# A change to a kernel

A Trainium2 kernel in Tile. Each change is traced through the code before it is run; then its result is given, and at the end why.

## The inputs

From the reference program:

~~~python
D_MODEL = 1024
BATCH = 1
SEQ = 1024
DEPTH = 1
ATT_HEADS = 16
ATT_HEAD_DIM = 64
KV_LATENT = 128
IDX_HEADS = 8
IDX_DIM = 64
TOPK_MAX = 256
Q_BLOCK = 128
REL_BUCKETS = 32
REL_MAX_DIST = 128
SSM_INNER = 2 * D_MODEL
SSM_HEAD_DIM = 64
SSM_HEADS = SSM_INNER // SSM_HEAD_DIM
SSM_GROUPS = 4
SSM_HEADS_PER_GROUP = SSM_HEADS // SSM_GROUPS
SSM_STATE = 128
SSM_CONV = 4
SSM_CHUNK = 128
SSM_XBC = SSM_INNER + 2 * SSM_GROUPS * SSM_STATE
FFN_DIM = 2816
FFN_CONV = 3
EPS = 1e-6
IN_SPLITS = (
    ATT_HEADS * ATT_HEAD_DIM,
    KV_LATENT,
    IDX_HEADS * IDX_DIM,
    IDX_DIM,
    IDX_HEADS,
    SSM_INNER,
    SSM_XBC,
    SSM_HEADS,
    D_MODEL,
    D_MODEL,
)
IN_COLS = sum(IN_SPLITS)
MEM_TOKENS = 256
ROPE_THETA = 10000.0
RMS_EPS = 1e-6
NEG_INF = -1e30
MLA_HEADS = 8
Q_LORA = 256
KV_LORA = 128
MLA_NOPE = 64
MLA_ROPE = 32
MLA_QK = MLA_NOPE + MLA_ROPE
MLA_V = 64
MLA_W = MLA_HEADS * MLA_V
DIFF_HEADS = 4
DIFF_D = 32
DIFF_V = 2 * DIFF_D
MEM_HEADS = 4
def setup_inputs(seed=0):
    out = dict(first_inputs(seed))
    for name, value in second_inputs(seed + 1).items():
        if name != "x":
            out[name + "_2"] = value
    return out
def setup_inputs(seed=0):
    import zlib
    import numpy as np
    out = dict(_drawn_inputs(seed))
    spreads = {}
    factors = {'kv_norm': 5.002,
     'conv_ssm_b': 6.474,
     'conv_ffn_b': 7.479,
     'norm_g_2': 8.0,
     'mla_q_norm_g_2': 8.0,
     'mla_kv_norm_g_2': 8.0,
     'mla_qn_g_2': 8.0,
     'mla_kn_g_2': 8.0,
     'diff_qn_g_2': 8.0,
     'diff_kn_g_2': 8.0,
     'diff_lambda_2': 3.97,
     'diff_subln_g_2': 8.0,
     'mem_norm_g_2': 8.0,
     'mem_qn_g_2': 8.0,
     'mem_kn_g_2': 8.0}
    for name, (base, spread) in spreads.items():
        noise = np.random.default_rng([zlib.crc32(name.encode()), seed]).standard_normal(out[name].shape)
        drawn = base * np.exp(spread * noise) if base else spread * noise
        out[name] = __import__('jax').numpy.asarray(drawn.astype(out[name].dtype))
    for name, factor in factors.items():
        out[name] = (out[name] * factor).astype(out[name].dtype)
    return out
~~~

## The kernel

This version passes the check below. Parts that the changes do not touch are left out, as marked.

~~~python
import math
import numpy as np
import concourse.bacc as bacc
import concourse.bass as bass
import concourse.tile as tile
from concourse import mybir
F32 = mybir.dt.float32
F32R = mybir.dt.float32r
BF16 = mybir.dt.bfloat16
F16 = mybir.dt.float16
I32 = mybir.dt.int32
AF = mybir.ActivationFunctionType
ALU = mybir.AluOpType
AX = mybir.AxisListType
PSUM = bass.MemoryType.PSUM
DRAM = bass.MemoryType.DRAM
S = 1024
NB = 8
NEG = -1e30
TOPK = 256
EPS = 1e-6
# ... lines 22 to 106 left out
class Build:
    def __init__(self, nc, tc, I, out, dbg=None, stop=None):
        self.nc, self.tc, self.I, self.out = nc, tc, I, out
        self.dbg = dbg or (lambda *a: None)
        self.stop = stop
    def slab(self, name, dt=F32, shape=(128, 1024)):
        return self.sp.tile(list(shape), dt, name=name, tag="slab")
    def t4(self, name, dt=F32, shape=(128, 1024)):
        return self.tp.tile(list(shape), dt, name=name, tag="t4")
    def t2(self, name, dt=F32, shape=(128, 512)):
        return self.tp.tile(list(shape), dt, name=name, tag="t2")
    def sm(self, name, n, dt=F32):
        return self.mp.tile([128, n], dt, name=name, tag=f"m{n}", bufs=2 if n >= 128 else 8)
    def acc(self, name="acc"):
        return self.pa.tile([128, 1024], F32, name=name, tag="acc")
    def b1(self, name="b1"):
        return self.pb.tile([128, 512], F32, name=name, tag="b1")
    def tt(self, o, a, b, op):
        return self.nc.vector.tensor_tensor(o, a, b, op)
    def ts(self, o, a, s1, op0, s2=None, op1=None):
        if op1 is None:
            return self.nc.vector.tensor_scalar(o, a, s1, None, op0)
        return self.nc.vector.tensor_scalar(o, a, s1, s2, op0, op1)
    def stt(self, o, a, s, b, op0, op1):
        return self.nc.vector.scalar_tensor_tensor(out=o, in0=a, scalar=s, in1=b, op0=op0, op1=op1)
    def act(self, o, a, fn, **k):
        return self.nc.scalar.activation(o, a, fn, **k)
    def split(self, src, hi, lo):
        self.nc.scalar.copy(hi, src)
        self.tt(lo, src, hi.bitcast(F32), ALU.subtract)
# ... lines 137 to 144 left out
    def mm(self, out, l, r, start, stop):
        self.nc.tensor.matmul(out, l, r, start=start, stop=stop)
# ... lines 147 to 163 left out
        for _ in range(3):
# ... lines 165 to 167 left out
    def stats(self, tiles, gains=None):
        out = [self.b1("st") for _ in range(2)]
        ssum, n = None, len(tiles)
        for k, t in enumerate(tiles):
            sq = self.t4("sq")
            self.act(sq, t, AF.Square, **({} if gains is None else dict(scale=gains[:, k:k + 1])))
            if ssum is None:
                ssum = sq
            elif k < n - 1:
                self.tt(ssum, ssum, sq, ALU.add)
        for b in range(NB):
            bs = slice(b * 128, b * 128 + 128)
            for i, x in enumerate((ssum, sq)):
                self.mm(out[b // 4][:, (b % 4) * 128:(b % 4) * 128 + 128], x[:, bs], self.ones, i == 0, i == 1)
        return out
    def mean(self, v, st, cnt, add=EPS):
        for i, ps in enumerate(st):
            self.ts(v[:, 4 * i:4 * i + 4], ps.rearrange("p (b x) -> p b x", x=128)[:, :, 0], 1.0 / cnt, ALU.mult, add, ALU.add)
    def row_bcast(self, r, nblk=NB):
        dg = self.t4("dg")
        d3 = dg.rearrange("p (b x) -> p b x", x=128)
        self.tt(d3[:, :nblk, :], self.ident.unsqueeze(1).to_broadcast([128, nblk, 128]),
                r.unsqueeze(2).to_broadcast([128, nblk, 128]), ALU.mult)
        out = []
        for t in range(0, nblk * 128, 512):
            m = min(512, nblk * 128 - t)
            ps = self.b1("rb")
            self.mm(ps[:, :m], self.ones, dg[:, t:t + m], True, True)
            out.append(ps)
        return out
    def scale_rows(self, dst, src, g, rb):
        for i, ps in enumerate(rb):
            self.stt(dst[:, i * 512:i * 512 + 512], src[:, i * 512:i * 512 + 512], g, ps, ALU.mult, ALU.mult)
    def norm_T(self, tiles, cnt=1024.0):
        v, r = self.sm("ms", 8), self.sm("rinv", 8)
        self.mean(v, self.stats(tiles), cnt)
        self.rsqrt(r, v, 8)
        return self.row_bcast(r)
    def run(self):
        nc, tc, I = self.nc, self.tc, self.I
        with tc.tile_pool(name="const", bufs=1) as self.cp, \
                tc.tile_pool(name="wts", bufs=2) as self.wp, \
                tc.tile_pool(name="slabs", bufs=self.NSLAB) as self.sp, \
                tc.tile_pool(name="t4p", bufs=5) as self.tp4, \
                tc.tile_pool(name="t2p", bufs=6) as self.tp2, \
                tc.tile_pool(name="small", bufs=3) as self.mp, \
                tc.tile_pool(name="dram", bufs=1, space=DRAM) as self.dp, \
                tc.tile_pool(name="pacc", bufs=2, space=PSUM) as self.pa, \
                tc.tile_pool(name="pb1", bufs=4, space=PSUM) as self.pb:
            self.load_consts()
            with tc.tile_pool(name="ph1", bufs=1) as self.cp:
                att = self.block1()
            if att is None:
                return
            with tc.tile_pool(name="ph2", bufs=1) as self.cp:
                self.consts2()
                with tc.tile_pool(name="ph1b", bufs=2) as self.fp:
                    self.ffn(att)
# ... lines 226 to 232 stand in the diff
    def t2(self, name, dt=F32, shape=(128, 512)):
        return self.tp2.tile(list(shape), dt, name=name, tag="t2")
    def cload(self, name, src, shape, dt=F32):
        t = self.cp.tile(list(shape), dt, name=name)
        self.nc.sync.dma_start(t, src)
        return t
    def load_consts(self):
        I, nc = self.I, self.nc
        with self.tc.high_priority():
            cm = self.cload("cm", I["c_mats"], (128, 7, 128))
        self.ident, self.ones, self.tri = cm[:, 0, :], cm[:, 1, :], cm[:, 2, :]
        self.sel127, self.cdiag, self.bones, self.flip = cm[:, 3, :], cm[:, 4, :], cm[:, 5, :], cm[:, 6, :]
        nm = self.cload("norms", I["norms"], (128, 56))
        self.g_mix, self.g_ffn, self.g_fin, self.g_2, self.g_mem, self.g_ssm = (
            nm[:, 0:8], nm[:, 8:16], nm[:, 16:24], nm[:, 24:32], nm[:, 32:40], nm[:, 40:56])
# ... lines 248 to 252 left out
    def block1(self):
        nc, tc, I = self.nc, self.tc, self.I
        xt = []
        with tc.high_priority():
# ... lines 257 to 269 left out
        hs, hf = [], []
# ... lines 271 to 302 left out
        ps = self.acc("ctp")
# ... lines 304 to 311 left out
        self.gD = {k: self.dp.tile([8, 128, 1024], F32, name=k + "D") for k in ("w_ga", "w_gs")}
        fill = [("w_ga", t) for t in range(8)] + [("w_gs", t) for t in range(8)]
# ... lines 314 to 321 left out
        sc = {}
# ... lines 323 to 346 left out
        mk = self.topk(sc)
# ... lines 348 to 381 left out
    def ffn(self, att):
        nc, I = self.nc, self.I
# ... lines 384 to 389 left out
        for t in range(8):
            a = self.dense(I["w_ao"][t], ah)
            th, ms = self.t4("gal"), self.t4("msl")
# ... lines 393 to 419 left out
        for gn in FFN_GROUPS:
            ac = []
            for t in range(t0, t0 + gn):
# ... lines 423 to 435 left out
                p = (self.slab("fah", F32R), self.slab("fal", F32R) if t >= t0 + 2 else
                     self.fp.tile([128, 1024], F32R, name="fal", tag="fx"))
# ... lines 438 to 443 left out
        self.x2 = x1
        for t in range(8):
            self.dbg(f"x2_{t}", x1[t])
    def spill_split(self, dram, t, a, scale=1.0):
        hi, lo = self.t4("sph", F32R), self.t4("spl", F32R)
        self.act(hi, a, AF.Copy, scale=scale)
# ... lines 450 to 457 left out
    def ssm_scalars(self, dtr, dtb, alog):
        nc = self.nc
        P = self.cp
        def T(n):
            return P.tile([128, 8, 32], F32, name=n)
# ... lines 463 to 467 left out
        self.act(e, e, AF.Exp, scale=-1.0)
# ... lines 469 to 482 left out
        ps = self.b1("acm")
# ... lines 484 to 514 left out
        self.act(o, a, AF.Identity, scale=w[:, j, 3:4], bias=self.cb[:, j:j + 1])
# ... lines 516 to 518 left out
        self.act(th, o, AF.Tanh, scale=0.5)
        self.stt(o, th, 1.0, o, ALU.add, ALU.mult)
        return o
    def ssm_group(self, g, hs):
        nc, I = self.nc, self.I
# ... lines 524 to 530 left out
        for c in range(NB):
# ... lines 532 to 535 left out
            s3 = sg.rearrange("p (h l) -> p h l", h=8)
# ... lines 537 to 590 left out
        sq = []
# ... lines 592 to 604 left out
    def topk(self, sc):
# ... lines 606 to 608 left out
        M = self.cp
        def T(n, dt=F32):
            return M.tile([128, 6], dt, name=n)
# ... lines 612 to 614 left out
        def count(i, b, scalar, op):
            nc.vector.tensor_scalar(jk[:, :nn[b]], sc[b][:, :nn[b]], scalar, 0.0, op, ALU.add,
                                    accum_out=cnt[:, i:i + 1])
# ... lines 618 to 636 left out
        mk = {}
# ... lines 638 to 645 left out
        for i, b in enumerate(bs):
# ... lines 647 to 655 left out
            mk[b] = m
            self.dbg(f"mk{b}", m)
        return mk
    def near_bias(self):
        nc, I = self.nc, self.I
        rbt = self.cp.tile([32, 16], F32, name="relb")
        nc.sync.dma_start(rbt, I["rel_bias"])
        oh = self.t2("oh")
        nc.sync.dma_start(oh[:32, :384], I["c_onehot"])
        ps = self.b1("rbp")
        self.mm(ps[:16, :384], rbt, oh[:32, :384], True, True)
        rs = self.t2("rbs")
        nc.scalar.copy(rs[:16, :256], ps[:16, :256])
        nc.vector.memset(rs[:16, 256:384], NEG)
        d = self.dp.tile([16, 384], F32, name="rbD")
        nc.sync.dma_start(d, rs[:16, :384])
        nearD = self.dp.tile([16, 128, 256], F32, name="nearD")
        for i in range(4):
            rv = self.t4("nearv")
            nc.sync.dma_start(rv, bass.AP(tensor=d.tensor, offset=d.offset + i * 4 * 384,
                                          ap=[[1, 128], [384, 4], [1, 256]]))
            t = self.t4("near")
            for e in range(2):
                ps = self.b1("nearp")
                self.mm(ps, self.flip, rv[:, e * 512:e * 512 + 512], True, True)
# ... lines 681 to 695 stand in the diff
        nc.sync.dma_start(ct, cTD)
        cT = (self.slab("cTh", F32R), self.slab("cTl", F32R))
        self.split(ct, *cT)
        att = [None] * 8
        sums = [None] * 8
        st = {}
        def values(hq):
            wvh, wvl = self.load_w(I["wuv"][:, hq * 256:hq * 256 + 256], 256)
            vs = []
            for s in range(4):
                ps = self.b1("vps")
                for b in range(2):
                    bs = slice((2 * s + b) * 128, (2 * s + b) * 128 + 128)
                    for i, (x, y) in enumerate(((cT[0], wvh), (cT[1], wvh), (cT[0], wvl))):
                        self.mm(ps[:, b * 256:b * 256 + 256], x[:, bs], y[:, :256], i == 0, i == 2)
                v = self.slab("vst", F32R, (128, 2, 4, 2, 64))
                self.vsplit(v, ps.rearrange("p (b h d) -> p b h d", b=2, h=4))
                vs.append(v)
            return vs
        def head(h):
            if h % 4 == 0:
                st["v"] = values(h // 4)
            if h % 2 == 0:
                st["w"] = self.load_w(I["wuk"][:, h * 128:h * 128 + 256], 256)
                sums[h // 2] = self.sm("sums1", 16)
# ... lines 721 to 723 left out
            for i, (w, c) in enumerate(((wkh, cT[0]), (wkh, cT[1]), (wkl, cT[0]))):
                for t in range(2):
                    self.mm(ps[:, t * 512:t * 512 + 512], w[:, (h % 2) * 128:(h % 2) * 128 + 128],
                            c[:, t * 512:t * 512 + 512], i == 0, i == 2)
            K = (self.slab("kkh", F32R), self.slab("kkl", F32R))
            self.split(ps, *K)
# ... lines 730 to 774 stand in the diff
        if r is None:
            r = self.sm("rsums", 16)
            nc.vector.reciprocal(r, sums)
        R = self.t4("Rb")
        nc.scalar.copy(R.rearrange("p (a d) -> p a d", d=64), r.unsqueeze(2).to_broadcast([128, 16, 64]))
        for hf in range(2):
            rb = self.b1("Rt")
            for b in range(4):
                nc.tensor.transpose(rb[:, b * 128:b * 128 + 128], R[:, (4 * hf + b) * 128:(4 * hf + b) * 128 + 128], self.ident)
            self.tt(A[:, hf * 512:hf * 512 + 512], A[:, hf * 512:hf * 512 + 512], rb, ALU.mult)
    def consts2(self):
        nc, I = self.nc, self.I
        gr = self.cload("g_rows", bcast(I["g_rows"], 128, [[1, 384]]), (128, 384))
        self.g_mq, self.g_mk = gr[:, 0:96], gr[:, 96:192]
        self.g_dq, self.g_dk = gr[:, 192:224], gr[:, 224:256]
# ... lines 790 to 793 left out
        self.ident_r = self.cp.tile([128, 128], F32R, name="ident_r")
        nc.scalar.copy(self.ident_r, self.ident)
        self.cmask = self.cp.tile([128, 1024], BF16, name="cmask")
        nc.vector.memset(self.cmask[:, :896], 0.0)
        self.ts(self.cmask[:, 896:], self.cdiag, 1.0, ALU.mult)
        pos = self.cload("pos", I["pos"], (128, 8), I32)
        inv = self.cload("inv", I["c_inv"], (128, 16))
        pf = self.cp.tile([128, 8], F32, name="posf")
# ... lines 802 to 805 left out
        self.ts(k, an, 1.0 / (2 * math.pi), ALU.mult, 12582912.0, ALU.add)
        self.ts(k, k, -12582912.0, ALU.add)
        c1 = 6.28125
        c2 = float(np.float32(np.round((2 * math.pi - c1) * 2 ** 22) / 2 ** 22))
        c3 = 2 * math.pi - c1 - c2
        self.stt(r, k, -c1, an, ALU.mult, ALU.add)
        self.stt(r, k, -c2, r, ALU.mult, ALU.add)
        self.stt(r, k, -c3, r, ALU.mult, ALU.add)
        self.ts(r, r, 3.1415925, ALU.min, -3.1415925, ALU.max)
        self.sin = self.cp.tile([128, 8, 16], F32, name="sinT")
        self.cos = self.cp.tile([128, 8, 16], F32, name="cosT")
        self.act(self.sin, r, AF.Sin)
        self.act(k, r, AF.Abs)
        self.ts(k, k, -1.0, ALU.mult, math.pi / 2, ALU.add)
        self.act(self.cos, k, AF.Sin)
        lv = self.t2("lamv", F32, (128, 4, 32))
        nc.sync.dma_start(lv, bcast(I["lam_v"], 128, [[32, 4], [1, 32]]))
        l4 = lv.rearrange("p (a b) d -> p a b d", b=2)
        pr = self.t2("lamp", F32, (128, 2, 32))
        self.tt(pr, l4[:, :, 0, :], l4[:, :, 1, :], ALU.mult)
        ls = self.sm("lams", 2)
        nc.vector.tensor_reduce(ls, pr, AX.X, ALU.add)
        self.act(ls, ls, AF.Exp)
        self.nlam = self.cp.tile([128, 1], F32, name="nlam")
        self.tt(self.nlam, ls[:, 1:2], ls[:, 0:1], ALU.subtract)
# ... lines 831 to 836 stand in the diff
        nc = self.nc
        sq = self.t4("hsq")
        q3 = sq[:, :nh * d].rearrange("p (h d) -> p h d", h=nh)
        self.act(q3, x3, AF.Square)
        v, r = self.sm("hv", nh), self.sm("hr", nh)
        nc.vector.tensor_reduce(v, q3, AX.X, ALU.add)
        self.ts(v, v, 1.0 / d, ALU.mult, EPS, ALU.add)
        self.rsqrt(r, v, nh)
        if scale != 1.0:
            self.ts(r, r, scale, ALU.mult)
        self.tt(x3, x3, r.unsqueeze(2).to_broadcast([128, nh, d]), ALU.mult)
        self.tt(x3, x3, g.unsqueeze(1).to_broadcast([128, nh, d]), ALU.mult)
    def rope(self, x4, b0, nb, nh, out=None):
        out = x4 if out is None else out
# ... lines 851 to 853 left out
        ta, tb = self.t2("ra"), self.t2("rb_")
        a4 = ta[:, :n].rearrange("p (b h d) -> p b h d", b=nb, h=nh)
        b4 = tb[:, :n].rearrange("p (b h d) -> p b h d", b=nb, h=nh)
        x1, x2 = x4[..., 0:16], x4[..., 16:32]
        self.tt(a4, x2, sn, ALU.mult)
# ... lines 859 to 863 left out
    def proj_tok(self, hs, srcs):
        accs = [self.acc("pt0"), self.acc("pt1")]
        for w in range(2):
            wh, wl = self.load_w(srcs[w])
            for b in range(NB):
                o = accs[b // 4][:, (b % 4) * 256:(b % 4) * 256 + 256]
                for kk in range(4):
                    xh, xl = hs[w * 4 + kk]
                    c = slice(kk * 256, kk * 256 + 256)
                    bs = slice(b * 128, b * 128 + 128)
                    for i, (x, y) in enumerate(((xh, wh), (xl, wh), (xh, wl))):
                        self.mm(o, x[:, bs], y[:, c], w == 0 and kk == 0 and i == 0 and b % 2 == 0,
                                w == 1 and kk == 3 and i == 2 and b % 2 == 1)
        outs = []
        for i, a in enumerate(accs):
            s = self.slab("ptk")
            self.tt(s.rearrange("p (b c) -> p b c", b=4), a.rearrange("p (b c) -> p b c", b=4),
                    self.r2[:, 4 * i:4 * i + 4].unsqueeze(2).to_broadcast([128, 4, 256]), ALU.mult)
            outs.append(s)
        return outs
    def softmax(self, ps, n, mask, sm, P=None):
        nc = self.nc
        P = self.slab("P2") if P is None else P
        nm = self.sm("nm2", 1)
        if mask:
            nc.vector.tensor_tensor_reduce(out=P[:, :n], in0=ps[:, :n], in1=self.cmask[:, 1024 - n:],
                                           scale=-1.0, scalar=-NEG, op0=ALU.add, op1=ALU.min, accum_out=nm)
            self.act(P[:, :n], P[:, :n], AF.Exp, scale=-1.0, bias=nm, accum_out=sm)
        else:
            nc.vector.tensor_reduce(nm, ps[:, :n], AX.X, ALU.max, negate=True)
            self.act(P[:, :n], ps[:, :n], AF.Exp, bias=nm, accum_out=sm)
        return P
    def scores(self, passes, b, n):
        ps = self.acc("s2")
        m = max(n, 256)
        for i, (q, k) in enumerate(passes):
            for t in range(0, m, 512):
# ... lines 901 to 945 stand in the diff
        self.nc.scalar.copy(t[r], o[q])
# ... lines 947 to 953 stand in the diff
        for k in range(8):
            hi, lo = self.slab("h3h", F32R), self.slab("h3l", F32R)
            self.act(hi, x2[k], AF.Copy, scale=self.gg[:, k:k + 1])
            self.stt(lo, x2[k], self.gg[:, k:k + 1], hi.bitcast(F32), ALU.mult, ALU.subtract)
# ... lines 958 to 975 stand in the diff
        self.qkD = self.dp.tile([8, 2, 96, 2, 1024], F32, name="qkD")
# ... lines 977 to 988 stand in the diff
        def z2(t):
            a = self.dense(I["w_z2"][t], hs)
            az, th = self.t4("z2a"), self.t4("z2t")
            self.tt(az, a, rb2, ALU.mult)
# ... lines 993 to 1004 stand in the diff
            prev.append((no, r))
            if len(prev) == 2:
                if fill:
# ... lines 1008 to 1013 stand in the diff
        for s in mq:
            self.headnorm(s.rearrange("p (h d) -> p h d", d=64), 16, 64, self.g_eq, 0.125)
# ... lines 1016 to 1029 stand in the diff
        for t in order:
            y = self.t4("yl")
            nc.sync.dma_start(y, self.yD[t])
            p = (self.slab("yh", F32R), self.slab("yl", F32R))
            self.split(y, *p)
# ... lines 1035 to 1041 stand in the diff
            self.tt(x, x, a, ALU.add)
            nc.sync.dma_start(self.out[t * 128:t * 128 + 128, :], x)
    def spill_T(self, x, dst):
        for i in range(2):
            tp = self.acc("spT")
            for b in range(NB):
                nc_in = x[b // 4][:, (b % 4) * 256 + i * 128:(b % 4) * 256 + i * 128 + 128]
                self.nc.tensor.transpose(tp[:, b * 128:b * 128 + 128], nc_in, self.ident)
            hl = self.t4("spTh", F32R), self.t4("spTl", F32R)
            self.split(tp, *hl)
            for a in range(2):
                self.nc.sync.dma_start(dst[i][a], hl[a].bitcast(F32))
    def ystore(self, t, O):
        self.nc.sync.dma_start(self.yD[t], O)
        self.dbg(f"Y{t}", O)
    def zload(self, t):
        z = self.t4("zl")
        self.nc.sync.dma_start(z, self.zD[t])
        return z
    def mem_kv(self):
        nc, I = self.nc, self.I
        for k in range(8):
            m = self.t2("memt")
            nc.sync.dma_start(m[:, :256], I["memT"][k * 128:k * 128 + 128, :])
            self.act(m[:, :256], m[:, :256], AF.Square)
# ... lines 1067 to 1070 left out
        ps = self.b1("mst")
# ... lines 1072 to 1076 left out
        ms = [(self.slab("mh", F32R, (128, 4, 256)), self.slab("ml", F32R, (128, 4, 256))) for _ in range(2)]
# ... lines 1078 to 1097 left out
        self.mvs = self.slab("mvs", F32, (128, 2, 4, 64))
        nc.vector.tensor_copy(self.mvs.rearrange("p b h d -> p b (h d)"), kv[:, :, 256:512])
        kn = self.t2("mkn")
# ... lines 1101 to 1104 left out
        for h in range(4):
            K2 = self.t2("mk2", F32R, (128, 2, 2, 2, 64))
            src = kb4[:, :, h].to_broadcast([128, 2, 2, 64])
            nc.scalar.copy(K2[:, 0], src)
            self.tt(K2[:, 1], src, K2[:, 0].bitcast(F32), ALU.subtract)
            tp = self.pb.tile([128, 512], F32R, name="mkt", tag="b1")
# ... lines 1111 to 1114 left out
            nc.scalar.copy(self.mkT[h // 2][:, h % 2], tp.bitcast(F32))
    def mem_units(self):
        nc = self.nc
        st = {}
        def head(h):
            if h % 2 == 0:
                st["s", h // 2] = self.sm("sums3", 16)
            qT = self.slab("mqT", F32R)
# ... lines 1123 to 1149 stand in the diff
        self.ystore(t, O)
    def diff_norm(self, x, g, sc):
        for s in range(2):
            self.headnorm(x[s].rearrange("p (h d) -> p h d", d=32), 32, 32, g, sc)
            self.rope(x[s].rearrange("p (b h d) -> p b h d", b=4, h=8), 4 * s, 4, 8)
    def diff_units(self, vs):
        nc = self.nc
        st = {}
        def stacked(i, m):
            T = self.slab("dT", F32R)
            r0 = (m % 4) * 32
            src = self.dD[i, m // 4, :, r0:r0 + 32, :]
            for e in range(2):
                for a in range(2):
# ... lines 1164 to 1192 stand in the diff
            r0 = self.sm("r0i", 16)
            nc.vector.reciprocal(r0, st["r", h // 2])
            sq = self.t4("dsq")
            self.act(sq, O, AF.Square)
            v, r_ = self.sm("dv_", 16), self.sm("dr_", 16)
            ps = self.b1("dss")
            for b in range(NB):
                self.mm(ps[:, 2 * b:2 * b + 2], sq[:, b * 128:b * 128 + 128], self.bones[:, 0:128:64], b == 0, b == 7)
            self.ts(v, ps[:, 0:16], 1.0 / 64, ALU.mult)
            self.tt(v, v, r0, ALU.mult)
            self.tt(v, v, r0, ALU.mult)
            self.ts(v, v, EPS, ALU.add)
            self.rsqrt(r_, v, 16)
            self.tt(r_, r_, r0, ALU.mult)
# ... lines 1207 to 1213 stand in the diff
        sq = self.t4("cks")
        v, r = self.sm("ckv", 8), self.sm("ckr", 8)
        s3 = sq.rearrange("p (b d) -> p b d", b=8)
        for s in range(2):
            self.act(s3[:, 4 * s:4 * s + 4], kv_[s][:, :, 0:128], AF.Square)
        nc.vector.tensor_reduce(v, s3, AX.X, ALU.add)
        self.ts(v, v, 1.0 / 128, ALU.mult, EPS, ALU.add)
# ... lines 1221 to 1225 left out
        for b in range(NB):
            nc.tensor.transpose(tp[:, b * 128:b * 128 + 128], kv_[b // 4][:, b % 4, 0:128], self.ident)
        kT = (self.slab("ckh", F32R), self.slab("ckl", F32R))
        self.act(kT[0], tp, AF.Copy, scale=self.kvn2)
        self.stt(kT[1], tp, self.kvn2, kT[0].bitcast(F32), ALU.mult, ALU.subtract)
        kr = self.cp.tile([128, 8, 32], F32, name="kr")
        krs = self.cp.tile([128, 8], F32, name="krs")
        krq = self.t2("krq", F32, (128, 8, 32))
        for s in range(2):
            nc.vector.tensor_copy(kr[:, 4 * s:4 * s + 4], kv_[s][:, :, 128:160])
        self.act(krq, kr, AF.Square)
# ... lines 1237 to 1239 left out
        sq = self.t4("cqs")
# ... lines 1241 to 1249 left out
        qT = []
# ... lines 1251 to 1260 left out
    def mla_heads(self, half):
        nc, I = self.nc, self.I
        qT, kT, kr, krs = self.lat
        ws = {}
        def products(bb):
# ... lines 1266 to 1276 left out
            K = self.slab("mlk", F32, (128, 2, 384))
            vs = self.t2("mlv", F32, (128, 2, 4, 64))
            for e in range(2):
# ... lines 1280 to 1291 left out
                p3 = pk.rearrange("p (h d) -> p h d", h=4)
# ... lines 1293 to 1296 left out
        def norms(bb, q, K):
# ... lines 1298 to 1303 left out
            sq = self.t2("ksq", F32, (128, 8, 64))
# ... lines 1305 to 1307 left out
            v2 = v.rearrange("p (b h) -> p b h", b=2)
# ... lines 1309 to 1315 left out
            for h in range(4):
                tp = self.b1("mlt")
                for i, x in enumerate((q4, k4)):
                    for e in range(2):
                        nc.tensor.transpose(tp[:96, (2 * i + e) * 128:(2 * i + e) * 128 + 128], x[:, e, h, :], self.ident)
                hl = self.t2("mlth", F32R), self.t2("mltl", F32R)
                self.split(tp[:96], hl[0][:96], hl[1][:96])
                for i in range(2):
                    nc.sync.dma_start(self.qkD[half * 4 + h, i, :, :, bb * 256:bb * 256 + 256],
                                      hl[i][:96].rearrange("p (a c) -> p a c", a=2).bitcast(F32))
        return [(lambda bb=bb: products(bb), lambda r, bb=bb: norms(bb, *r)) for bb in range(4)]
    def mla_units(self):
        nc = self.nc
        st = {}
        def head(h):
            if h % 4 == 0:
                st["v"] = []
                for s in range(2):
                    v = self.slab("mlvl", F32, (128, 4, 4, 64))
                    nc.sync.dma_start(v, self.vD[h // 4, :, 4 * s:4 * s + 4])
                    st["v"].append(v)
            if h % 2 == 0:
                st["s", h // 2] = self.sm("sums2", 16)
            TT = []
            for i in range(2):
                p = (self.slab("mlth", F32R), self.slab("mltl", F32R))
                for e in range(2):
# ... lines 1343 to 1369 stand in the diff
def kernel(**inputs):
    from concourse.bass_utils import run_bass_kernel_spmd
    a = {k: np.asarray(v) for k, v in inputs.items()}
    f = layout(a)
    nc = bacc.Bacc("TRN2", target_bir_lowering=False, num_devices=1)
    I = {k: nc.dram_tensor(k, v.shape, mybir.dt.from_np(v.dtype), kind="ExternalInput").ap() for k, v in f.items()}
# ... lines 1376 to 1378 left out
    return np.ascontiguousarray(r.results[0]["outT"].T)[None]
~~~

## The check

Each version is built for the chip and then run in the instruction-level simulator with its race detector on. The run must end, and the outputs must be finite and agree with the reference within bounds. A version can fail by a data race, a semaphore race, a deadlock, NaN or inf, wrong values, a read of memory that it has not written, or a refusal by the build. The simulator fills memory that was never written with NaN and refuses most reads of bytes that still belong to an earlier tile. Tile gives a tile its slot at its first write; tiles of one tag take their slots in the order in which the code first writes them, while other ready work may be reordered; a deadlock over slots is found when the kernel is built. The race detector takes semaphore waits and drains, with what follows from them, as order. Queue order serves between TensorE's matmuls and transposes, except in the row-tile case below; on another engine it does not order a compute instruction's write after an earlier compute instruction's read, whatever the distance. It also counts as data races, when nothing orders them, two engines on one PSUM bank and 32-partition quadrant, reads included; two matmuls from different row tiles of one tiling mode into one bank and quadrant; and two Pool instructions in which different Q7 cores both read or both write the same 16 partitions, the cores being counted from each operand's start partition. A wait on an engine's compute instruction covers its earlier compute instructions. Most reads of SBUF or PSUM bytes last written under another tensor's name are refused, padding included.

## Change 1, to the kernel above

~~~diff
--- before.py
+++ after.py
@@ -226,7 +226,9 @@
                 if self.stop:
                     return
                 with tc.tile_pool(name="ph2b", bufs=1) as self.fp:
-                    self.block2()
+                    self.project2()
+                with tc.tile_pool(name="ph2c", bufs=4) as self.fp:
+                    self.mix2()
     NSLAB = 32
     def t4(self, name, dt=F32, shape=(128, 1024)):
         return self.tp4.tile(list(shape), dt, name=name, tag="t4")
@@ -681,15 +683,27 @@
                 nc.scalar.copy(t[:, e * 512:e * 512 + 512], ps)
             nc.sync.dma_start(nearD[4 * i:4 * i + 4].rearrange("h p k -> p h k"), t.rearrange("p (h k) -> p h k", h=4))
         return nearD
-    def pipeline(self, units):
-        prev = None
+    @staticmethod
+    def merge(*lists):
+        out, pos, done = [], [0] * len(lists), [0.0] * len(lists)
+        total = [sum(c for c, _ in l) or 1.0 for l in lists]
+        while True:
+            left = [i for i, l in enumerate(lists) if pos[i] < len(l)]
+            if not left:
+                return out
+            i = min(left, key=lambda i: done[i] / total[i])
+            out.append(lists[i][pos[i]])
+            done[i] += lists[i][pos[i]][0]
+            pos[i] += 1
+    def chain(self, units):
+        out, prev = [], []
         for sc, ou in units:
-            r = sc()
-            if prev is not None:
-                with self.tc.high_priority():
-                    prev[0](prev[1])
-            prev = (ou, r)
-        prev[0](prev[1])
+            out += self.merge(prev, sc)
+            prev = ou
+        return out + prev
+    def steps(self, l):
+        for _, f in l:
+            f()
     def attention1(self, cTD, nearD, mk):
         nc, I = self.nc, self.I
         ct = self.t4("ctl")
@@ -730,45 +744,44 @@
             near = self.t4("near1", F32, (128, 256))
             nc.sync.dma_start(near, nearD[h])
             return q, K, near, st["v"]
-        def scores(h, g):
-            if g == 0:
+        def score(h, g, Ps, b):
+            if b == 0:
                 st[h] = head(h)
             q, K, near, vs = st[h]
             s3 = sums[h // 2].rearrange("p (b e) -> p b e", e=2)
-            Ps = []
-            for b in range(4 * g, 4 * g + 4):
-                n = 128 * (b + 1)
-                nfar = max(0, n - 256)
-                nr = near
-                if b >= 2:
-                    nr = self.t4("nearm", F32, (128, 256))
-                    nc.gpsimd.tensor_tensor(nr, near, mk[b][:, nfar:n], ALU.add)
-                ps = self.scores([(q, K[0]), (q, K[1])], b, n)
-                P = self.slab("P1")
-                nm = self.sm("nm", 2)
-                if nfar:
-                    nc.vector.tensor_tensor_reduce(
-                        out=P[:, :nfar], in0=ps[:, :nfar], in1=mk[b][:, :nfar], scale=-1.0,
-                        scalar=-NEG, op0=ALU.add, op1=ALU.min, accum_out=nm[:, 0:1])
+            n = 128 * (b + 1)
+            nfar = max(0, n - 256)
+            nr = near
+            if b >= 2:
+                nr = self.t4("nearm", F32, (128, 256))
+                nc.gpsimd.tensor_tensor(nr, near, mk[b][:, nfar:n], ALU.add)
+            ps = self.scores([(q, K[0]), (q, K[1])], b, n)
+            P = self.slab("P1")
+            nm = self.sm("nm", 2)
+            if nfar:
                 nc.vector.tensor_tensor_reduce(
-                    out=P[:, nfar:n], in0=ps[:, nfar:n], in1=nr[:, 256 - (n - nfar):], scale=-1.0,
-                    scalar=nm[:, 0:1] if nfar else -NEG, op0=ALU.add, op1=ALU.min,
-                    accum_out=nm[:, 1:2])
-                self.act(P[:, :n], P[:, :n], AF.Exp, scale=-1.0, bias=nm[:, 1:2], accum_out=s3[:, b, h % 2:h % 2 + 1])
-                Ps.append(P)
-            return Ps
-        def output(h, g, Ps):
-            vs = st[h][3]
+                    out=P[:, :nfar], in0=ps[:, :nfar], in1=mk[b][:, :nfar], scale=-1.0,
+                    scalar=-NEG, op0=ALU.add, op1=ALU.min, accum_out=nm[:, 0:1])
+            nc.vector.tensor_tensor_reduce(
+                out=P[:, nfar:n], in0=ps[:, nfar:n], in1=nr[:, 256 - (n - nfar):], scale=-1.0,
+                scalar=nm[:, 0:1] if nfar else -NEG, op0=ALU.add, op1=ALU.min,
+                accum_out=nm[:, 1:2])
+            self.act(P[:, :n], P[:, :n], AF.Exp, scale=-1.0, bias=nm[:, 1:2], accum_out=s3[:, b, h % 2:h % 2 + 1])
+            Ps.append(P)
+        def finish(h, g, o):
             t = h // 2
             if h % 2 == 0 and g == 0:
                 att[t] = self.slab("att")
-            o = self.pv(Ps, g, lambda j: vs[j // 2][:, j % 2, h % 4].rearrange("p a d -> p (a d)"))
             self.fold(att[t][:, g * 512:g * 512 + 512], o, h % 2)
             if h % 2 == 1 and g == 1:
                 self.div_rows(att[t], sums[t])
                 self.dbg(f"att{t}", att[t])
-        self.pipeline([(lambda h=h, g=g: scores(h, g), lambda Ps, h=h, g=g: output(h, g, Ps))
-                       for h in range(16) for g in range(2)])
+        def unit(h, g):
+            Ps = []
+            return ([(b + 1, lambda b=b: score(h, g, Ps, b)) for b in range(4 * g, 4 * g + 4)],
+                    self.pv_split(Ps, g, lambda j: st[h][3][j // 2][:, j % 2, h % 4].rearrange("p a d -> p (a d)"),
+                                  lambda o: finish(h, g, o)))
+        self.steps(self.chain([unit(h, g) for h in range(16) for g in range(2)]))
         return att
     def div_rows(self, A, sums, r=None):
         nc = self.nc
@@ -831,6 +844,9 @@
         self.ts(self.nlam, self.nlam, -LAM_INIT, ALU.add)
         self.gg = self.cp.tile([128, 8], F32, name="gg")
         self.tt(self.gg, self.g_fin, self.g_2, ALU.mult)
+        self.g2 = self.cp.tile([128, 8, 2], F32, name="g2")
+        nc.vector.memset(self.g2, 1.0)
+        self.tt(self.g2[:, :, 1], self.g_fin, self.g_fin, ALU.mult)
         self.subg = self.cp.tile([128, 1], F32, name="subg")
         self.ts(self.subg, self.subln, 0.5 * (1.0 - LAM_INIT), ALU.mult)
     def headnorm(self, x3, nh, d, g, scale):
@@ -901,45 +917,50 @@
                 w = max(min(512, m - t), 256)
                 self.mm(ps[:, t:t + w], q[:, b * 128:b * 128 + 128], k[:, t:t + w], i == 0, i == len(passes) - 1)
         return ps
-    def pv(self, Ps, g, vst, causal=True, nkb=None):
-        nc = self.nc
-        o = self.b1("pv")
+    def pv_steps(self, Ps, g, mult, fin, evac, causal=True, nkb=None):
         nkb = 4 * g + 4 if causal else nkb
-        for j in range(nkb):
+        st = {}
+        def step(j):
+            if j == 0:
+                st["o"] = self.b1("pv")
+            o = st["o"]
             first = max(0, j - 4 * g) if causal else 0
             pt = self.b1("pt2")
             for i in range(first, 4):
-                nc.tensor.transpose(pt[:, i * 128:i * 128 + 128], Ps[i][:, j * 128:j * 128 + 128], self.ident)
+                self.nc.tensor.transpose(pt[:, i * 128:i * 128 + 128], Ps[i][:, j * 128:j * 128 + 128], self.ident)
+            c = slice(first * 128, 512)
+            mult(o, j, evac(j, pt, c, first == 3), c, j == 0, j == nkb - 1)
+            if j == nkb - 1:
+                fin(o)
+        return [(4.0 - (max(0, j - 4 * g) if causal else 0), lambda j=j: step(j)) for j in range(nkb)]
+    def pv_split(self, Ps, g, vst, fin):
+        def evac(j, pt, c, narrow):
+            if narrow:
+                pf = self.t2("pf")
+                self.nc.scalar.copy(pf[:, c], pt[:, c])
+                return [pf]
+            p = self.t2("ph2", F32R), self.t2("pl2", F32R)
+            self.split(pt[:, c], p[0][:, c], p[1][:, c])
+            return p
+        def mult(o, j, ps, c, first, last):
             v = vst(j)
-            c = slice(first * 128, 512)
-            if first == 3:
-                pf = self.t2("pf")
-                nc.scalar.copy(pf[:, c], pt[:, c])
-                self.mm(o[:, c], v.bitcast(F32), pf[:, c], False, j == nkb - 1)
-                continue
-            ph, pl = self.t2("ph2", F32R), self.t2("pl2", F32R)
-            self.split(pt[:, c], ph[:, c], pl[:, c])
-            self.mm(o[:, c], v, ph[:, c], j == 0, False)
-            self.mm(o[:, c], v, pl[:, c], False, j == nkb - 1)
-        return o
-    def pv32(self, dst, Ps, g, vst, e, causal=True, nkb=None, alt=2):
-        nc = self.nc
-        o = self.b1("pv")
+            if len(ps) == 1:
+                v = v.bitcast(F32)
+            for i, p in enumerate(ps):
+                self.mm(o[:, c], v, p[:, c], first and i == 0, last and i == len(ps) - 1)
+        return self.pv_steps(Ps, g, mult, fin, evac)
+    def pv32(self, Ps, g, vst, e, fin, causal=True, nkb=None, dve=()):
         r = slice(e * 64, e * 64 + 64)
-        nkb = 4 * g + 4 if causal else nkb
-        for j in range(nkb):
-            first = max(0, j - 4 * g) if causal else 0
-            pt = self.b1("pt2")
-            for i in range(first, 4):
-                nc.tensor.transpose(pt[:, i * 128:i * 128 + 128], Ps[i][:, j * 128:j * 128 + 128], self.ident)
-            c = slice(first * 128, 512)
+        def evac(j, pt, c, narrow):
             pf = self.t2("pf")
-            if alt and j % alt == alt - 1:
-                nc.vector.tensor_copy(pf[:, c], pt[:, c])
+            if j in dve:
+                self.nc.vector.tensor_copy(pf[:, c], pt[:, c])
             else:
-                nc.scalar.copy(pf[:, c], pt[:, c])
-            self.mm(o[r, c], vst(j), pf[:, c], j == 0, j == nkb - 1)
-        return o[r]
+                self.nc.scalar.copy(pf[:, c], pt[:, c])
+            return pf
+        def mult(o, j, pf, c, first, last):
+            self.mm(o[r, c], vst(j), pf[:, c], first, last)
+        return self.pv_steps(Ps, g, mult, lambda o: fin(o[r]), evac, causal, nkb)
     def fold(self, dst, o, e):
         t = self.t2("fold")
         r, q = slice(e * 64, e * 64 + 64), slice(64 - e * 64, 128 - e * 64)
@@ -947,7 +968,7 @@
         self.tt(dst[r], o[r], t[r], ALU.add)
     def vsplit(self, dst, src):
         self.split(src, dst[..., 0, :], dst[..., 1, :])
-    def block2(self):
+    def project2(self):
         nc, I = self.nc, self.I
         x2 = self.x2
         hs = []
@@ -958,18 +979,26 @@
             hs.append((hi, lo))
         r1, r2 = self.cp.tile([128, 8], F32, name="r1"), self.cp.tile([128, 8], F32, name="r2")
         v1, v2 = self.sm("v1", 8), self.sm("v2", 8)
-        self.mean(v1, self.stats(x2), 1024)
-        self.mean(v2, self.stats(x2, self.g_fin), 1024, 0.0)
+        ps = self.b1("st")
+        for k in range(8):
+            sq = self.t4("sq")
+            self.act(sq, x2[k], AF.Square)
+            for b in range(NB):
+                self.mm(ps[:, 2 * b:2 * b + 2], sq[:, b * 128:b * 128 + 128], self.g2[:, k, :],
+                        k == 0 and b == 0, k == 7 and b == NB - 1)
+        p3 = ps[:, 0:16].rearrange("p (b m) -> p b m", m=2)
+        self.ts(v1, p3[:, :, 0], 1.0 / 1024, ALU.mult, EPS, ALU.add)
+        self.ts(v2, p3[:, :, 1], 1.0 / 1024, ALU.mult)
         self.rsqrt(r1, v1, 8)
         self.tt(v2, v2, r1, ALU.mult)
         self.tt(v2, v2, r1, ALU.mult)
         self.ts(v2, v2, EPS, ALU.add)
         self.rsqrt(r2, v2, 8)
         self.tt(r2, r1, r2, ALU.mult)
-        self.r2 = r2
-        xfD = self.dp.tile([8, 128, 1024], F32, name="xfD")
+        self.r1, self.r2 = r1, r2
+        self.xfD = self.dp.tile([8, 128, 1024], F32, name="xfD")
         for k in range(8):
-            nc.sync.dma_start(xfD[k], x2[k])
+            nc.sync.dma_start(self.xfD[k], x2[k])
         self.wkv = self.fp.tile([128, 2, 2, 512], F32R, name="wkv")
         self.zD = self.dp.tile([8, 128, 1024], F32, name="zD")
         self.yD = self.dp.tile([8, 128, 1024], F32, name="yD")
@@ -977,12 +1006,8 @@
         self.vD = self.dp.tile([2, 128, 8, 4, 64], F32, name="vD")
         self.dD = self.dp.tile([2, 2, 2, 128, 1024], F32, name="dD")
         self.mD = self.dp.tile([2, 2, 128, 1024], F32, name="mD")
-        dq = self.proj_tok(hs, I["w_p2"][2])
-        dk = self.proj_tok(hs, I["w_p2"][3])
         ck = self.proj_tok(hs, I["w_p2"][1])
-        self.diff_norm(dq, self.g_dq, 1.0 / math.sqrt(32))
         cq = self.proj_tok(hs, I["w_p2"][0])
-        self.diff_norm(dk, self.g_dk, 1.0)
         rb2 = self.slab("rb2")
         for i, ps in enumerate(self.row_bcast(r2)):
             nc.scalar.copy(rb2[:, i * 512:i * 512 + 512], ps)
@@ -993,12 +1018,14 @@
             self.act(th, az, AF.Tanh, scale=0.5)
             self.stt(th, th, 1.0, az, ALU.add, ALU.mult)
             nc.sync.dma_start(self.zD[t], th)
+        self.mla_latents(cq, ck)
+        dq = self.proj_tok(hs, I["w_p2"][2])
+        dk = self.proj_tok(hs, I["w_p2"][3])
+        self.diff_norm(dq, self.g_dq, 1.0 / math.sqrt(32))
         self.spill_T(dq, [self.dD[0, i] for i in range(2)])
-        z2(0)
-        self.mla_latents(cq, ck)
-        z2(1)
+        self.diff_norm(dk, self.g_dk, 1.0)
         self.spill_T(dk, [self.dD[1, i] for i in range(2)])
-        fill = [lambda t=t: z2(t) for t in range(2, 8)]
+        fill = [lambda t=t: z2(t) for t in range(8)]
         prev = []
         for pr, no in self.mla_heads(0) + self.mla_heads(1):
             r = pr()
@@ -1008,6 +1035,8 @@
                     fill.pop(0)()
                 f, r = prev.pop(0)
                 f(r)
+        for f in fill:
+            f()
         mq = self.proj_tok(hs, I["w_p2"][5])
         f, r = prev.pop(0)
         f(r)
@@ -1016,14 +1045,13 @@
         self.mem_kv()
         dv = self.proj_tok(hs, I["w_p2"][4])
         self.spill_T(mq, [self.mD[i] for i in range(2)])
-        D = self.diff_units([x.rearrange("p (b h d) -> p b h d", b=4, h=4) for x in dv])
-        M = self.mla_units()
-        units = self.mem_units()
-        for i in range(8):
-            units += M[2 * i:2 * i + 2] + D[i:i + 1]
-        self.pipeline(units)
+        self.dv = [x.rearrange("p (b h d) -> p b h d", b=4, h=4) for x in dv]
+    def mix2(self):
+        nc, I = self.nc, self.I
+        D = self.chain(self.mem_units() + self.diff_units(self.dv))
+        self.steps(self.merge(self.chain(self.mla_units()), D))
         rb1 = self.slab("rb1")
-        for i, ps in enumerate(self.row_bcast(r1)):
+        for i, ps in enumerate(self.row_bcast(self.r1)):
             nc.scalar.copy(rb1[:, i * 512:i * 512 + 512], ps)
         ys = [None] * 8
         order = (6, 7, 4, 5, 0, 1, 2, 3)
@@ -1035,7 +1063,7 @@
             ys[t] = p
         for t in range(8):
             x = self.slab("xo")
-            nc.sync.dma_start(x, xfD[t])
+            nc.sync.dma_start(x, self.xfD[t])
             self.stt(x, x, self.g_fin[:, t:t + 1], rb1, ALU.mult, ALU.mult)
             self.dbg(f"xf{t}", x)
             a = self.dense(I["w_o2"][t], ys, order=order)
@@ -1123,27 +1151,30 @@
             r0 = (h % 2) * 64
             nc.sync.dma_start(qT.bitcast(F32), self.mD[h // 2, :, r0:r0 + 64, :])
             return qT
-        def scores(h, g):
-            if g == 0:
+        def score(h, g, Ps, b):
+            if b == 0:
                 st[h] = head(h)
+            if b == 4 * g:
+                P = self.slab("Pm", F32, (128, 4, 256))
+                Ps += [P[:, i] for i in range(4)]
             qT, kT = st[h], self.mkT[h // 2][:, h % 2]
             s3 = st["s", h // 2].rearrange("p (b e) -> p b e", e=2)
-            P = self.slab("Pm", F32, (128, 4, 256))
-            for b in range(4 * g, 4 * g + 4):
-                ps = self.b1("ms")
-                for i in range(2):
-                    self.mm(ps[:, :256], qT[:, b * 128:b * 128 + 128], kT[:, i * 256:i * 256 + 256], i == 0, i == 1)
-                self.softmax(ps, 256, False, s3[:, b, h % 2:h % 2 + 1], P[:, b % 4])
-            return [P[:, i] for i in range(4)]
-        def output(h, g, Ps):
+            ps = self.b1("ms")
+            for i in range(2):
+                self.mm(ps[:, :256], qT[:, b * 128:b * 128 + 128], kT[:, i * 256:i * 256 + 256], i == 0, i == 1)
+            self.softmax(ps, 256, False, s3[:, b, h % 2:h % 2 + 1], Ps[b % 4])
+        def finish(h, g, o):
             if h % 2 == 0 and g == 0:
                 st["O", h // 2] = self.slab("Ymem")
             O = st["O", h // 2]
-            o = self.pv32(O, Ps, g, lambda j: self.mvs[:, j, h], h % 2, False, 2)
             nc.scalar.copy(O[(h % 2) * 64:(h % 2) * 64 + 64, g * 512:g * 512 + 512], o)
             if h % 2 == 1 and g == 1:
                 self.gated(6 + h // 2, O, st["s", h // 2])
-        return [(lambda h=h, g=g: scores(h, g), lambda Ps, h=h, g=g: output(h, g, Ps)) for h in range(4) for g in range(2)]
+        def unit(h, g):
+            Ps = []
+            return ([(2, lambda b=b: score(h, g, Ps, b)) for b in range(4 * g, 4 * g + 4)],
+                    self.pv32(Ps, g, lambda j: self.mvs[:, j, h], h % 2, lambda o: finish(h, g, o), False, 2))
+        return [unit(h, g) for h in range(4) for g in range(2)]
     def gated(self, t, O, sums):
         self.stt(O, O, 0.5, self.zload(t), ALU.mult, ALU.mult)
         self.div_rows(O, sums)
@@ -1164,29 +1195,25 @@
                     o = (2 * a + e if i == 0 else 2 * e + a) * 32
                     nc.sync.dma_start(T[o:o + 32].bitcast(F32), src[a])
             return T
-        def scores(h, g):
-            if g == 0:
+        def score(h, g, Ps, b):
+            if b == 0:
                 st[h] = [(stacked(0, 2 * h + m), stacked(1, 2 * h + m)) for m in range(2)]
                 if h % 2 == 0:
                     st["r", h // 2] = self.sm("r0", 16)
             T = st[h]
             r03 = st["r", h // 2].rearrange("p (b e) -> p b e", e=2)
-            Ps = []
-            for b in range(4 * g, 4 * g + 4):
-                n = 128 * (b + 1)
-                s0, s1, rho = r03[:, b, h % 2:h % 2 + 1], self.sm("s1", 1), self.sm("rho", 1)
-                P0 = self.softmax(self.scores([T[0]], b, n), n, True, s0)
-                P1 = self.softmax(self.scores([T[1]], b, n), n, True, s1, self.t4("Pd"))
-                nc.vector.reciprocal(s1, s1)
-                self.stt(rho, s0, self.nlam, s1, ALU.mult, ALU.mult)
-                self.stt(P0[:, :n], P1[:, :n], rho, P0[:, :n], ALU.mult, ALU.add)
-                Ps.append(P0)
-            return Ps
-        def output(h, g, Ps):
+            n = 128 * (b + 1)
+            s0, s1, rho = r03[:, b, h % 2:h % 2 + 1], self.sm("s1", 1), self.sm("rho", 1)
+            P0 = self.softmax(self.scores([T[0]], b, n), n, True, s0)
+            P1 = self.softmax(self.scores([T[1]], b, n), n, True, s1, self.t4("Pd"))
+            nc.vector.reciprocal(s1, s1)
+            self.stt(rho, s0, self.nlam, s1, ALU.mult, ALU.mult)
+            self.stt(P0[:, :n], P1[:, :n], rho, P0[:, :n], ALU.mult, ALU.add)
+            Ps.append(P0)
+        def finish(h, g, o):
             if h % 2 == 0 and g == 0:
                 st["O", h // 2] = self.slab("Ydiff")
             O = st["O", h // 2]
-            o = self.pv32(O, Ps, g, lambda j: vs[j // 4][:, j % 4, h], h % 2, alt=0)
             nc.scalar.copy(O[(h % 2) * 64:(h % 2) * 64 + 64, g * 512:g * 512 + 512], o)
             if not (h % 2 == 1 and g == 1):
                 return
@@ -1207,7 +1234,11 @@
             self.stt(O, O, self.subg, self.zload(4 + h // 2), ALU.mult, ALU.mult)
             self.div_rows(O, None, r_)
             self.ystore(4 + h // 2, O)
-        return [(lambda h=h, g=g: scores(h, g), lambda Ps, h=h, g=g: output(h, g, Ps)) for h in range(4) for g in range(2)]
+        def unit(h, g):
+            Ps = []
+            return ([(b + 1, lambda b=b: score(h, g, Ps, b)) for b in range(4 * g, 4 * g + 4)],
+                    self.pv32(Ps, g, lambda j: vs[j // 4][:, j % 4, h], h % 2, lambda o: finish(h, g, o)))
+        return [unit(h, g) for h in range(4) for g in range(2)]
     def mla_latents(self, cq, ck):
         nc = self.nc
         kv_ = [s.rearrange("p (b d) -> p b d", b=4) for s in ck]
@@ -1343,27 +1374,28 @@
                     nc.sync.dma_start(p[e][:96].bitcast(F32), self.qkD[h, e, :, i, :])
                 TT.append((p[0][:96], p[1][:96]))
             return TT, st["v"]
-        def scores(h, g):
-            if g == 0:
+        def score(h, g, Ps, b):
+            if b == 0:
                 st[h] = head(h)
             (qh, ql), (kh, kl) = st[h][0]
             s3 = st["s", h // 2].rearrange("p (b e) -> p b e", e=2)
-            Ps = []
-            for b in range(4 * g, 4 * g + 4):
-                n = 128 * (b + 1)
-                ps = self.scores([(qh, kh), (qh, kl), (ql, kh)], b, n)
-                Ps.append(self.softmax(ps, n, True, s3[:, b, h % 2:h % 2 + 1]))
-            return Ps
-        def output(h, g, Ps):
-            vs = st[h][1]
+            n = 128 * (b + 1)
+            ps = self.scores([(qh, kh), (qh, kl), (ql, kh)], b, n)
+            P = self.fp.tile([128, 512], F32, name="Ph", tag="half") if g == 0 else None
+            Ps.append(self.softmax(ps, n, True, s3[:, b, h % 2:h % 2 + 1], P))
+        def finish(h, g, o):
             if h % 2 == 0 and g == 0:
                 st["O", h // 2] = self.slab("Ymla")
             O = st["O", h // 2]
-            o = self.pv32(O, Ps, g, lambda j: vs[j // 4][:, j % 4, h % 4], h % 2)
             nc.scalar.copy(O[(h % 2) * 64:(h % 2) * 64 + 64, g * 512:g * 512 + 512], o)
             if h % 2 == 1 and g == 1:
                 self.gated(h // 2, O, st["s", h // 2])
-        return [(lambda h=h, g=g: scores(h, g), lambda Ps, h=h, g=g: output(h, g, Ps)) for h in range(8) for g in range(2)]
+        def unit(h, g):
+            Ps = []
+            return ([(b + 1, lambda b=b: score(h, g, Ps, b)) for b in range(4 * g, 4 * g + 4)],
+                    self.pv32(Ps, g, lambda j: st[h][1][j // 4][:, j % 4, h % 4], h % 2, lambda o: finish(h, g, o),
+                              dve=(1, 3, 5)))
+        return [unit(h, g) for h in range(8) for g in range(2)]
 def program(nc, I, out, dbg=None, stop=None):
     with tile.TileContext(nc, schedule_with_timeline_sim=True) as tc:
         Build(nc, tc, I, out, dbg, stop).run()
~~~

### Trace

1. Hunks, in order.
 - `run`: `block2` becomes `project2` under pool ph2b (bufs=1) and `mix2` under a new pool ph2c (bufs=4).
 - `pipeline` is replaced by `merge`, `chain` and `steps`.
 - `attention1`: per-block `score`, `finish` and `unit`. Tags slab, t4, m2, m16, b1 and acc.
 - `consts2`: new `g2` [128,8,2].
 - `pv`/`pv32` become `pv_steps`, `pv_split` and `pv32`. The b1 tile "pv" now lives across steps.
 - `project2`: the sums of squares go to one b1 tile at columns 0:16. `r1` and `xfD` go on self. The projections are reordered and `fill` covers t 0..7.
 - `mix2`: the MLA chain is merged with the mem+diff chain.
 - `mem_units`, `diff_units`, `mla_units`: per-block steps. The g=0 tiles of MLA use tag "half", [128,512].

2. `merge`, run by hand. `chain` starts with `prev=[]`, so its total is `0 or 1.0`. The index is not in `left`, so the scores come out alone.
 For a g=1 unit, pv costs are 4,4,4,4,4,3,2,1 = 26. For the next g=0 scores they are 1+2+3+4 = 10. The last score is chosen at 6/10 and the last pv step at 25/26. Each list keeps its order.
 Could a pv step run before its `Ps` is filled? No: `out += self.merge(prev, sc)` places a unit's pv one block after its scores, and the outer merge keeps each chain's order.

3. Closures. `unit(h, g)` binds h, g and a fresh `Ps`; `lambda b=b` and `lambda j=j` bind the rest.
 `Ps += [...]` in mem extends the passed list in place. At g=1 it runs at b == 4, before `Ps[b % 4]`.
 For values, `st[h][3]` and `st[h][1]` are looked up late. Does `st["v"] = []` at h=4 destroy head 3's values? `head` returned the old list object into `st[3]`, so pv(3,1) reads the old tiles.

4. Accumulation in "pv". The flag is `first and i == 0` with first = (j == 0).
 At g=0, j=0, c is 0:512, so the whole width is started. Then j=1 writes 128:512, j=2 256:512 and j=3 384:512, accumulating.
 The narrow case has j = 4g+3, at least 3, so its start is False as before. At g=1, j=0..4 cover the full width and j=7 only the last block. Stop falls at j == nkb-1.
 Mem passes `False, 2`, landing on `causal, nkb`: j=0 and 1, first=0.
 The other stream's matmuls between steps go to other banks. By the Trainium skill's PSUM page a start clears bits only in its own bank and written quadrants, so an open sum survives.

5. b1 slots: four. In `mix2` both chains may hold an open "pv", leaving two for "pt2", "ms", "dss" and "Rt".
 Can the code demand five at once? A step holds its own o, the other o and one pt: three. In `finish`, o is copied out by `nc.scalar.copy(O[...], o)` before "dss" or "Rt" is taken, and each of those is read before the next. In `attention1`, `values` takes "vps" with one o open: two. "s2" tiles are consumed by their softmax before the next is taken, so acc's two slots serve. PSUM stays at 4 + 4 banks.

6. Slab slots in `mix2`: 32.
 MLA worst point is score(4,0) during pv(3,1): v 2+2, TT 4, P2 4 (the new unit is in "half"), Ymla 1, giving 13.
 Diff worst: dT 4, P2 4+4, Ydiff 1, dv 2, giving 15. That is 28 together.
 The mem stage holds `mvs`, one qT, two Pm, one Ymem and dv, which is smaller even with two further slabs for `mkT`. Every slot is freed by code above its next claim.

7. "half": score(h+1,0) claims four, last held by unit (h,0). Its pv is merged with score(h,1), which is wholly earlier. Four slots suffice.
 Width: g=0 has n up to 512. `P[:, :n]` fits, and the transposes read block i only for j ≤ i, which was written.

8. Small tag m16, 8 slots. With two streams, could the diff finish run short?
 After `nc.vector.reciprocal(r0, st["r", h // 2])` the old "r0" has no reader left. Live are r0i, dv_, dr_ and the next pair's r0: four.
 MLA position: D totals 128 + 288 = 416 and MLA 8·72 = 576. Finish(1,1) of diff is near 282/416, which is MLA cost 390, inside head 5. Head 6 only begins at 406, so one sums2 is live. Total five, leaving three for `rsqrt`, whose body is left out. At the last finish it is four. The old sequence held three there after the reciprocal. That leaves a modest, not closed, risk.
 m1 (nm2, s1, rho) holds at most a few of eight.

9. `attention1` slabs. Previously four new P1 were taken before any pv of the old unit, with 8 P1 live. Interleaving frees none later, and "att" is first written in `fold`, after the pv, as before. The peak at the doubled value tiles (h=4, 8, 12) is no higher. near1 and nearm use two of five t4 slots. The Pool add reads `near` and `mk`, both SBUF.

10. New statistics. Each of 8 k steps writes `ps[:, 2*b:2*b+2]` for 8 blocks. Start is only at k=0, b=0.
 Is block 1 at k=0 added to old data? The start cleared the bank's bits over all four quadrants, and its write set only columns 0:2. Columns 2:4 therefore overwrite, and k=1 adds.
 Output row = token, column 0 weight 1, column 1 g_fin². This equals the old Square with scale g_fin. `memset(self.g2, 1.0)` precedes the column-1 write. v2 gets no EPS, as with add 0.0. Operands are fp32 on both sides, moving width 2, as the "dss" matmul already has.

11. `project2` slabs. x2 (8) + hs (16) = 24, and x2's last read is the `xfD` store. Then hs 16, ck 2, cq 2, rb2 1, with the latents.
 The latents' `qT` count is in left-out lines. Two hi/lo pairs would make 4. With kT 2, dq 2 and dk 2 the sum is 27, cq and ck being dead by then. dq and dk are spilled before `mla_heads`, so that stage holds no more than before.
 `fill`: 8 entries, popped on 7 of 8 trips, and the loop after it runs z2(7). All zD rows are written before `zload`. At that point one unit is pending instead of two.

12. Pool closing. ph2b prints only `wkv`: 2·2·512·4 = 8192 bytes. ph2c takes 4·2048 = 8192 bytes. g2 adds 64 bytes.
 Is anything from ph2b read in `mix2`? `wkv` serves the latent products, all in `project2`. r1 and nlam are in cp; mvs and dv are slabs; xfD, zD, yD, qkD, vD, dD and mD are in DRAM. `mkT` is allocated in left-out lines, and nothing printed shows whether it came from `self.fp`.

13. DVE evacuation set `(1, 3, 5)`: each pt2 is read by one engine, in its own bank, after the PE transposes, with Tile's waits between. No new DMA aliasing appears. Column halves `o[r]` stay within one tile and its M=64 position.

14. Weighing. No printed line shows a certain fault. The riskiest new access is the interleaved open "pv" sum with shared `Ps`, closed by `out += self.merge(prev, sc)` and by separate banks. Residual doubt rests on the unseen places of `mkT` and the `rsqrt` temporaries. The forecast is that the version runs and agrees.

Verdict before the run: it passes the check (chance of passing: 82 in 100).

### Result

The version passed the check.

## Why change 1 passed

A near version produced NaN or inf:

~~~text
NonfiniteError: zD_17996 has 131072 nan elements, 100%
~~~

From that version to this one:

~~~diff
--- before.py
+++ after.py
@@ -1036,4 +1036,6 @@
                 f, r = prev.pop(0)
                 f(r)
+        for f in fill:
+            f()
         mq = self.proj_tok(hs, I["w_p2"][5])
         f, r = prev.pop(0)
~~~

The place that could most easily have broken is the gate store `nc.sync.dma_start(self.zD[t], th)`. The change drops the direct calls `z2(0)` and `z2(1)` and puts all eight tiles into `fill = [lambda t=t: z2(t) for t in range(8)]`.

`self.mla_heads(0) + self.mla_heads(1)` gives 4 + 4 = 8 trips. The first trip only fills `prev` to one entry, so `if len(prev) == 2` holds on 7 trips and `fill.pop(0)()` runs `z2(0)` to `z2(6)`. The added `for f in fill: f()` runs `z2(7)`. The kernel before the change needed no such loop: it called tiles 0 and 1 directly and had six entries for seven pops.

The near version lacks exactly that loop, so row 7 of `zD` has no writer. `gated(6 + h // 2, O, ...)` at h = 3 calls `zload(7)`. The message gives 131072 nan elements, which is 128 · 1024, one row of `zD`, at 100%. It names `zD` but not the row; the count of pops makes it row 7. The deciding rule is the check's: memory never written holds NaN.

On a chip. No chip run of this version is shown, and a pass in the simulator leaves that open.

The trace in hindsight. The forecast was right. Step 11 decided it: "8 entries, popped on 7 of 8 trips, and the loop after it runs z2(7)", with all `zD` rows written before `zload`. That is the exact line the near version lacks, although step 14 ranked the interleaved "pv" sum as riskier. Step 12 left the place of `mkT` open and step 8 the temporaries of `rsqrt`, both in left-out lines; step 11 also assumed four `qT` slabs. The pass shows that no stale read or slot deadlock arose from them in this build.

To carry over. When direct calls are moved into a work list that a software pipeline drains, count the list entries against the trips that really pop, the warm-up trip excluded, and find the line that runs the remainder before the first read of its output.
